# A change to a kernel

A Trainium2 kernel in Tile. Each change is traced through the code before it is run; then its result is given, and at the end why.

## The inputs

From the reference program:

~~~python
D_MODEL = 1024
BATCH = 1
SEQ = 1024
DEPTH = 2
DEC_BATCH = 1
DEC_SEQ = 32
PAST_LEN = 256
CHUNK = 64
N_MIXERS = 2
N_SGU_LAYERS = (DEPTH + 1) // 2
N_POOL_LAYERS = DEPTH // 2
D_SGU = 2 * D_MODEL
SGU_GROUPS = 8
SGU_GROUP_DIM = D_SGU // SGU_GROUPS
SGU_LEN = 128
POOL_WINDOWS = (2, 4, 8, 16)
POOL_GROUPS = len(POOL_WINDOWS)
POOL_GROUP_DIM = D_MODEL // POOL_GROUPS
POOL_MAX_W = max(POOL_WINDOWS)
POOL_STATE = POOL_MAX_W - 1
D_FF = 4 * D_MODEL
N_MOD = 6
EPS = 1e-6
kernel_name = "hybrid_sgu_pool_stream_encoder_step"
_drawn_inputs = setup_inputs
def setup_inputs(seed: int = 0) -> dict:
    key = jax.random.key(seed)
    ks = jax.random.split(key, 20)
    f32 = jnp.float32
    nrm = lambda k, shape, s=1.0: (jax.random.normal(k, shape, f32) * s)
    return {
        "x_prompt": nrm(ks[0], (BATCH, SEQ, D_MODEL)),
        "x_sample": nrm(ks[1], (DEC_BATCH, DEC_SEQ, D_MODEL)),
        "cache_pool": nrm(ks[2], (N_POOL_LAYERS, DEC_BATCH, POOL_STATE, D_MODEL)),
        "c_prompt": nrm(ks[3], (BATCH, D_MODEL)),
        "c_sample": nrm(ks[4], (DEC_BATCH, D_MODEL)),
        "g_norm": 1.0 + nrm(ks[5], (DEPTH, 4, D_MODEL), 0.05),
        "w_ada": nrm(ks[6], (DEPTH, D_MODEL, N_MOD * D_MODEL), 0.5 * D_MODEL ** -0.5),
        "b_ada": nrm(ks[7], (DEPTH, N_MOD * D_MODEL), 0.02),
        "sgu_w_in": nrm(ks[8], (N_SGU_LAYERS, D_MODEL, 2 * D_SGU), D_MODEL ** -0.5),
        "sgu_g_v": 1.0 + nrm(ks[9], (N_SGU_LAYERS, D_SGU), 0.05),
        "sgu_w_s": nrm(ks[10], (N_SGU_LAYERS, SGU_GROUPS, SGU_LEN, SGU_LEN), SGU_LEN ** -0.5),
        "sgu_b_s": 1.0 + nrm(ks[11], (N_SGU_LAYERS, SGU_GROUPS, SGU_LEN), 0.1),
        "sgu_w_out": nrm(ks[12], (N_SGU_LAYERS, D_SGU, D_MODEL), D_SGU ** -0.5),
        "pool_w_grp": nrm(ks[13], (N_POOL_LAYERS, POOL_GROUPS, POOL_GROUP_DIM, POOL_GROUP_DIM), POOL_GROUP_DIM ** -0.5),
        "pool_scale": 1.0 + nrm(ks[14], (N_POOL_LAYERS, D_MODEL), 0.1),
        "ffn_w_up": nrm(ks[15], (DEPTH, D_MODEL, D_FF), D_MODEL ** -0.5),
        "ffn_w_down": nrm(ks[16], (DEPTH, D_FF, D_MODEL), D_FF ** -0.5),
    }
def setup_inputs(seed=0):
    import zlib
    import numpy as np
    out = dict(_drawn_inputs(seed))
    spreads = {}
    factors = {}
    for name, (base, spread) in spreads.items():
        noise = np.random.default_rng([zlib.crc32(name.encode()), seed]).standard_normal(out[name].shape)
        drawn = base * np.exp(spread * noise) if base else spread * noise
        out[name] = __import__('jax').numpy.asarray(drawn.astype(out[name].dtype))
    for name, factor in factors.items():
        out[name] = (out[name] * factor).astype(out[name].dtype)
    return out
~~~

## The kernel

This version passes the check below. Parts that the changes do not touch are left out, as marked.

~~~python
from collections import deque
from contextlib import ExitStack
import concourse.bass as bass
import concourse.tile as tile
from concourse import mybir
from concourse.masks import make_identity
from concourse._compat import with_exitstack
F32 = mybir.dt.float32
F32R = mybir.dt.float32r
AF = mybir.ActivationFunctionType
ALU = mybir.AluOpType
AX = mybir.AxisListType
P = 128
D = 1024
KB = D // P
SEQ = 1024
DEC = 32
SGU = 2048
FF = 4096
EPS = 1e-6
HALO = 16
NV = 2
TILES = [(0, 384, 0), (384, 384, 0), (768, 256, DEC)]
NT = len(TILES)
W_SLOTS = 16
RAW_SLOTS = 3
WINDOWS = (2, 4, 8, 16)
@with_exitstack
def tile_stream_encoder_step(
    ctx: ExitStack,
    tc: tile.TileContext,
    x_prompt,
# ... lines 33 to 40 left out
    sgu_g_v,
    sgu_w_s,
    sgu_b_s,
    sgu_w_out,
    pool_w_grp,
    pool_scale,
    ffn_w_up,
    ffn_w_down,
    y_prompt,
    y_sample,
    state_pool_prompt,
    state_sgu_sample,
    state_pool_sample,
):
    nc = tc.nc
    act = nc.scalar.activation
    mm = nc.tensor.matmul
    time = {"pe": 0.0, "dve": 0.0}
    def tick(us):
        time["pe"] += us
        time["dve"] = max(time["dve"], time["pe"] - 4.0)
    def on_dve(op, fixed, rate):
        def run(out, *args, **kw):
            n = 1
            for k in out.shape[1:]:
                n *= k
            time["dve"] += fixed + n / rate
            return op(out, *args, **kw)
        return run
    tt = on_dve(nc.vector.tensor_tensor, 0.16, 930.0)
    stt = on_dve(nc.vector.scalar_tensor_tensor, 0.16, 840.0)
    ts = on_dve(nc.vector.tensor_scalar, 0.1, 930.0)
    def pool(name, **kw):
        return ctx.enter_context(tc.tile_pool(name=name, bufs=1, reuse_waits="tile", **kw))
    const = pool("const")
    work = pool("work")
    small = pool("small")
    psum = pool("psum", space=bass.MemoryType.PSUM)
    dram = pool("dram", space=bass.MemoryType.DRAM)
    ncol = [p + s for _, p, s in TILES]
    segs = [
        [(0, p, 0)] + ([(p, s, 1)] if s else []) for _, p, s in TILES
    ]
# ... lines 84 to 95 left out
    vecs = [
        (const if i == 1 else small).tile([P, sum(k for _, k in parts)], F32, name=f"vec{i}")
        for i, parts in enumerate(rows)
    ]
    acc = [const.tile([P, KB, HALO + n], F32, name=f"acc{t}") for t, n in enumerate(ncol)]
    xd = [dram.tile([P, KB, n], F32, name=f"xd{t}") for t, n in enumerate(ncol)]
    vd = dram.tile([SEQ + DEC, SGU], F32, name="vd")
    LAST = [(0, 0, P), (P, 0, P), (ncol[-1] - P, P - DEC, DEC)]
    xsd = dram.tile([DEC, KB, P // DEC, ncol[-1]], F32, name="xsd")
    ident = const.tile([P, P], F32, name="ident")
    make_identity(nc, ident)
    onesr = const.tile([P, P], F32R, name="ones")
    one = work.tile([P, 384], F32, tag="c", bufs=3, name="one")
# ... lines 109 to 111 left out
    squares = small.tile([P, DEC], F32, name="squares")
# ... lines 113 to 119 left out
    inv = small.tile([P, 16], F32, name="inv")
    epsT = small.tile([P, 1], F32, name="eps")
# ... lines 122 to 124 left out
    def A(t, kb, c0=0, w=None):
        w = ncol[t] - c0 if w is None else w
        return acc[t][:, kb, HALO + c0 : HALO + c0 + w]
    def room(part, t, name, dtype=F32):
        return work.tile([P, KB, ncol[t]], dtype, tag=f"h{part}{t}", bufs=1, name=name)
    def ps_up(name):
        return psum.tile([P, 512], F32, tag="pu", bufs=2, name=name)
    def ps_dn(name):
        return psum.tile([P, 512], F32, tag="pd", bufs=3, name=name)
    def ps_ms(name):
        return psum.tile([P, 512], F32, tag="pm", bufs=3, name=name)
    def t_m(name):
        return work.tile([P, 384], F32, tag="m", bufs=3, name=name)
    def t_c(name):
        return work.tile([P, 384], F32, tag="c", bufs=3, name=name)
    def t_st(name):
        return small.tile([P, 4], F32, tag="st", bufs=6, name=name)
    def t_x(name, shape):
        return small.tile(shape, F32, tag="x3", bufs=3, name=name)
    def t_raw(name):
        return work.tile([P, 1024], F32, tag="raw", bufs=RAW_SLOTS, name=name)
    vec_rows = [t_m(f"row{i}") for i in range(3)]
    def load_vectors(queue, i, part):
        at = sum(k for _, k in rows[i][: part.start])
        for ap, k in rows[i][part]:
            queue.dma_start(vec_rows[i][at : at + k, :P], ap)
            at += k
    csil = small.tile([P, KB, NV], F32, name="csil")
    csil32 = work.tile([P, NV, 256], F32, tag="aa", bufs=2, name="csil32").rearrange(
        "p v (k m) -> p (v k) m", m=32
    )[:, 0:KB, :]
    def turn_conditions():
        raw = vec_rows[2]
        nc.vector.memset(csil32, 0.0)
        act(out=raw[0:16, P : 2 * P], in_=raw[0:16, :P], func=AF.Silu)
        act(out=raw[0:16, 2 * P : 2 * P + 1], in_=epsT[0:16, :], func=AF.Abs_reciprocal_sqrt)
        pt = ps_ms("csilT")
        nc.tensor.transpose(pt[:, 0:16], raw[0:16, P : 2 * P], ident[0:16, 0:16])
        nc.vector.tensor_copy(csil, pt[:, 0:16].rearrange("p (v k) -> p k v", v=NV))
        nc.vector.tensor_copy(csil32[:, :, 0:NV], csil)
    def turn_vector(i):
        raw, v = vec_rows[i], vecs[i]
        n = v.shape[1]
        pt = ps_ms("rowT")
        nc.tensor.transpose(pt[:, :n], raw[:n, :P], ident[:n, :n])
        nc.vector.tensor_copy(v, pt[:, :n])
    gT = vecs[0]
# ... lines 172 to 174 left out
    def g_of(l, f):
        return gT[:, (l * 4 + f) * 8 : (l * 4 + f) * 8 + 8]
    ssx = small.tile([P, 9], F32, name="ssx")
    nc.vector.memset(ssx, 1.0)
    shift = small.tile([P, 2, 2, KB, NV], F32, name="shift")
    coef = small.tile([P, 2, 4, NV, KB], F32, name="coef")
    stream = []
    witem = {}
    def add_w(key, ap, shape):
        stream.append(("w", key, ap, shape))
    def add_ada(l, j):
        sl, q = j // 2, j % 2
        ada_last[(l, sl)] = len(stream)
        stream.append(
            (
                "ada",
                (l, sl, q),
                w_ada[l][q * 512 : (q + 1) * 512, sl * 256 : (sl + 1) * 256].rearrange(
# ... lines 193 to 211 left out
    def add_x(b):
        if b < 8:
            ap = x_prompt[0, b * P : (b + 1) * P, :]
        else:
            ap = x_sample[0]
        stream.append(("x", b, ap, None))
    def v_item(p, q):
        return (
            ("v", p, q),
            sgu_w_in[0][q * 256 : (q + 1) * 256, SGU + p * 512 : SGU + (p + 1) * 512].rearrange(
                "(k p) f -> p k f", p=P
            ),
            (2, 512),
        )
    def w_vpiece(p):
        for q in range(4):
            add_w(*v_item(p, q))
# ... lines 229 to 273 left out
    def some_ada(n):
        for _ in range(min(n, len(rest))):
            add, l, j = rest.pop(0)
            add(l, j)
# ... lines 278 to 285 left out
    for j in range(8):
        add_ada(0, j)
    first_ada = len(stream)
    for b in range(6, 9):
        add_x(b)
# ... lines 291 to 300 left out
        w_groups(n)
        if n < 2:
            some_ada(8)
    for n, (l, c, tiles) in enumerate(passes):
        w_chunk(n)
        if l == 0:
            some_ada(12 if len(tiles) > 1 else 4 if c in (4, 5) and tiles == every[:1] else 0)
        elif len(tiles) > 1:
            some_ada(4)
    some_ada(99)
    worder = [s[1] for s in stream if s[0] == "w"]
    wpos = {k: i for i, k in enumerate(worder)}
    wdone = set()
    raws = {}
    loads = {}
    state = {"issued": 0, "next": 0, "raw": 0, "used": 0, "folds": 0, "early": 0}
    deferred = []
    def in_raw(k):
        kind, key = stream[k][:2]
        return kind != "x" and not (kind == "ada" and k < first_ada)
    junk = room("l", NT - 1, "xsq")
    x_room = {}
    x_rows = {}
    def x_place(b):
        if b == 0:
            x_room["x"] = room("h", 1, "x_rows0")
        elif b in (3, 6):
            x_room["x"] = room("h", NT - 1, f"x_rows{b}")
        if b == 5:
            r = work.tile([P, 1024], F32, tag="W", bufs=W_SLOTS, name="x_rows5")
            return r.rearrange("p (k n) -> p k n", n=P)
        if b == 8:
            return junk[:, :, P : 2 * P]
        at = b % 3 * D
        flat = x_room["x"].rearrange("p k n -> p (k n)")
        return flat[:, at : at + D].rearrange("p (k n) -> p k n", n=P)
    def issue():
        while state["issued"] < len(stream):
            k = state["issued"]
            kind, key, ap, shape = stream[k]
            if k < first_ada and (kind == "ada" or key == 5):
                if state["early"] == W_SLOTS // 2:
                    return
                state["early"] += 1
            if in_raw(k):
                if state["raw"] == RAW_SLOTS:
                    return
                state["raw"] += 1
                r = t_raw(f"raw{k}")
            elif kind == "x":
                r = x_place(key)
            else:
                r = work.tile([P, 1024], F32, tag="W", bufs=W_SLOTS, name=f"raw{k}")
            if kind == "x":
                nr = P if key < 8 else DEC
                i = nc.sync.dma_start(
                    r[:nr], ap.rearrange("t (k n) -> t k n", n=P)
                )
            else:
                i = nc.sync.dma_start(r.rearrange("p (a b) -> p a b", a=shape[0]), ap)
            raws[k] = r
            loads[key] = i.ins
            state["issued"] += 1
    def do_w(key, r):
        wh = work.tile([P, 1024], F32R, tag="W", bufs=W_SLOTS, name="wh_" + "_".join(map(str, key)))
        wl = work.tile([P, 1024], F32R, tag="W", bufs=W_SLOTS, name="wl_" + "_".join(map(str, key)))
        act(out=wh, in_=r, func=AF.Copy)
        witem[key] = (wh, wl)
        if key[:2] == ("v", 0):
            def low():
                tt(out=wl, in0=r, in1=wh.bitcast(F32), op=ALU.subtract)
                state["raw"] -= 1
                issue()
            late_lo.append(low)
# ... lines 375 to 396 left out
    def gather(name, parts):
        pa = ps_ms(name)
        for a, x in enumerate(parts):
            n = x.shape[1] * x.shape[2]
# ... lines 401 to 411 left out
    def do_ada_pe(l, sl, q, r):
        if q == 0:
            ada_acc[0] = ps_ms(f"ada{l}_{sl}")
        pa = ada_acc[0]
        for c in range(4):
# ... lines 417 to 428 left out
        nc.vector.transpose(out=s[:, :256], in_=pa[:, :256])
        def fold():
            x = s[:, :256].rearrange("p (h a j) -> p a h j", h=2, a=4)
            pb = gather(f"adat{l}_{sl}", [x[:, a, :, 0:NV] for a in range(4)])
            ada_finish(
                l, sl // 4, 2 * (sl % 4), pb[:, : 2 * NV].rearrange("p (k v) -> p k v", v=NV)
            )
        pe_folds.append(fold)
    def do_ada(l, sl, q, r, w):
        nq = w // 128
        if q == 0:
            aas = [
                work.tile([P, 512], F32, tag="aa", bufs=2, name=f"aa{l}_{sl}_{w}_{i}")
# ... lines 442 to 444 left out
            ada_acc["tiles"] = aas
# ... lines 446 to 459 left out
        if i == 0:
            ada_acc["sums"] = small.tile([P, NV, DEC], F32, tag="sums", bufs=2, name=f"sums{l}_{which}")
        sums = ada_acc["sums"]
        for j, x in enumerate(ada_acc["tiles"]):
            time["dve"] += 0.1 + 512 / 930.0
            nc.vector.transpose(out=r[:, j * 512 : (j + 1) * 512], in_=x)
        nb = w // DEC
        time["dve"] += 0.1 + 2 * w / 930.0
        nc.vector.tensor_reduce(
            out=sums[:, :, i * nb : (i + 1) * nb],
# ... lines 470 to 473 left out
        if i < ns - 1:
            return
        state["folds"] += 1
        def fold():
            state["folds"] -= 1
            x = sums.rearrange("p v (k a) -> p a v k", a=4)
            pa = gather(f"ada{l}_{which}", [x[:, a] for a in range(4)])
            ada_finish(l, which, 0, pa[:, : NV * KB].rearrange("p (v k) -> p k v", v=NV))
        defer(fold, fold_lag[0])
    fold_lag = [3.0]
    def defer(step, us=None):
        at = 0.0 if us is None else max(time["pe"], time["dve"]) + us
        deferred.append((at, step))
    def run_deferred(force=False):
        n = len(deferred)
        while n > 0 and (force or deferred[0][0] <= time["pe"]):
            deferred.pop(0)[1]()
            n -= 1
    def x_squares(b):
        r = x_rows[b]
        nr = P if b < 8 else DEC
        act(
            out=junk[:nr, :, :P],
            in_=r[:nr],
            func=AF.Square,
            accum_out=ssx[:nr, b : b + 1],
        )
    def x_turn(b):
        r = x_rows[b]
        t = min(b // 3, 2)
        c0 = (b - 3 * t) * P
        nr = P if b < 8 else DEC
        for half in range(2):
            pt = ps_ms(f"xT{b}_{half}")
            for i in range(4):
                k = half * 4 + i
                nc.tensor.transpose(
                    pt[:, i * nr : (i + 1) * nr], r[:nr, k, :], ident[:nr, :nr]
                )
            dst = acc[t][:, half * 4 : half * 4 + 4, HALO + c0 : HALO + c0 + nr]
            src = pt[:, : 4 * nr].rearrange("p (a b) -> p a b", a=4)
            if half == 0 or b == 0:
                nc.vector.tensor_copy(dst, src)
            else:
                act(out=dst, in_=src, func=AF.Copy)
    def do_x(b, r):
        x_rows[b] = r
    def stream_ready():
        k = state["next"]
        if k >= len(stream):
            return False
        if stream[k][0] == "w":
            i = wpos[stream[k][1]] - W_SLOTS // 2
            return i < 0 or worder[i] in wdone
        return True
    def stream_step():
        k = state["next"]
        kind, key, ap, shape = stream[k]
        issue()
        run_deferred(force=folds_hold(kind, key))
        r = raws.pop(k)
        if kind == "w":
            do_w(key, r)
        elif kind == "wide":
            do_ada(*key, r, 512)
        elif kind == "ada":
            if k < first_ada:
                do_ada_pe(*key, r)
            else:
                do_ada(*key, r, 256)
        else:
            do_x(key, r)
        state["next"] += 1
        if k < first_ada and (kind == "ada" or key == 5):
            state["early"] -= 1
        if in_raw(k) and not (kind == "w" and key[:2] == ("v", 0)):
            state["raw"] -= 1
        issue()
    def folds_hold(kind, key):
        if kind not in ("ada", "wide"):
            return False
        ns = 4 if kind == "ada" else 2
        return key[2] == 0 and key[1] % ns == 0 and state["folds"] > 1
    def stream_waits():
        kind, key = stream[state["next"]][:2]
        if kind == "w":
            return bool(fillers) and wpos[key] > state["used"] + 5 and time["dve"] > time["pe"] + 1.0
        if folds_hold(kind, key):
            return True
        return kind in ("ada", "wide") and time["dve"] > time["pe"] + 0.5
    def need_w(key):
        state["used"] = max(state["used"], wpos[key])
        while key not in witem:
            assert stream_ready(), key
            stream_step()
        return witem[key]
    def need_ada(l, which):
        k = max(ada_last[(l, which * 4 + i)] for i in range(4))
        while state["next"] <= k:
            assert stream_ready()
            stream_step()
        run_deferred(True)
        run_deferred(True)
    def w_finish(key):
        wdone.add(key)
# ... lines 579 to 581 left out
    def pull(force=False):
        def open_(f):
            return force or gates.get(f[0], 0.0) <= time["pe"]
        if sticky:
            f = sticky[-1]
            if not open_(f):
                return False
            sticky.pop()
        else:
            f = next((f for f in list(fillers)[:2] if open_(f)), None)
            if f is None:
                return False
        try:
            step = next(f[1])
        except StopIteration:
            fillers.remove(f)
            return True
        if step is True:
            sticky.append(f)
        elif step is not False:
            gates[f[0]] = max(time["pe"], time["dve"]) + step
        return True
    def weave(streams=1):
        if streams:
            n = 0
            run_deferred()
            while n < streams and stream_ready() and not stream_waits():
                stream_step()
                n += 1
        while time["dve"] < time["pe"] and fillers:
            if not pull():
                break
    def finish(tag):
        while any(f[0] == tag for f in fillers):
            pull(True)
    def diagonals(t, r0, blk, dg, tag):
        pb = ps_ms(f"pb_{tag}")
        for b, (c0, w) in enumerate(blk):
            act(out=dg[:w, c0 : c0 + w], in_=ident[:w, :w], func=AF.Copy, scale=r0[:w, b : b + 1])
        for b, (c0, w) in enumerate(blk):
            mm(pb[:, c0 : c0 + w], ones[:w, :], dg[:w, c0 : c0 + w], start=True, stop=True)
        return pb
    def roots(r0, ms, q, ss):
        ts(ms, ss, 1.0 / D, EPS, op0=ALU.mult, op1=ALU.add)
        act(out=r0, in_=ms, func=AF.Abs_reciprocal_sqrt)
        tt(out=q, in0=r0, in1=r0, op=ALU.mult)
        stt(out=q, in0=q, scalar=-0.5, in1=ms, op0=ALU.mult, op1=ALU.mult)
        stt(out=r0, in0=q, scalar=1.5, in1=r0, op0=ALU.add, op1=ALU.mult)
    def spread(t, ss, tag, out, dg):
        npr, nsm = TILES[t][1], TILES[t][2]
        blk = [(c * P, P) for c in range(npr // P)] + ([(npr, nsm)] if nsm else [])
        nb = len(blk)
        ms, r0, q = t_st(f"ms_{tag}"), t_st(f"r0_{tag}"), t_st(f"q_{tag}")
        roots(r0[:, :nb], ms[:, :nb], q[:, :nb], ss[:, :nb])
        yield False
        out.append(diagonals(t, r0, blk, dg, tag))
        yield False
    class Stat:
        def __init__(self, t, tag, split=True):
            self.t, self.tag, self.n, self.split = t, tag, ncol[t], split
        def square(self, k, src=None):
# ... lines 643 to 651 left out
            if w == 1:
                for j in [k - 1] if k < 7 else [6, 7] if self.split else [6]:
                    if j == 1 and not self.split:
                        stt(
                            out=sq[:, 0, :],
# ... lines 657 to 670 left out
            if k + w == KB and self.split:
                self.parts = [
                    work.tile([P, 384], F32R, tag=g, bufs=3, name=f"s{g}_{self.tag}") for g in "cm"
# ... lines 674 to 684 left out
        def finish(self, out):
            n = self.n
            yield 1.2
            pn = ps_ms(f"pn_{self.tag}")
            for i, x in enumerate(self.parts):
                mm(pn[:, :n], onesr, x[:, :n], start=i == 0, stop=i == 1)
            tick(0.4)
            q = t_m(f"q_{self.tag}")[:, :n]
            r = work.tile([P, 384], F32, tag="rr", bufs=2, name=f"r_{self.tag}")[:, :n]
# ... lines 694 to 700 left out
    def residual(st, l, cf, tag, out, store=True, stat=True):
# ... lines 702 to 704 left out
        def load(k2):
            xos[k2] = t_x(f"xo_{tag}_{k2}", [P, 2, n])
            nc.sync.dma_start(xos[k2], xd[t][:, 2 * k2 : 2 * k2 + 2, :])
        got = []
        yield from st.finish(got)
# ... lines 710 to 732 left out
        if store:
            nc.sync.dma_start(xd[t], acc[t][:, :, HALO:])
        out.append(st2)
    def modulate(st, l, cf, sh, keep=False):
        t = st.t
        got = []
        yield from st.finish(got)
        yield from apply(t, l, cf, sh, got[0])
    def apply(t, l, cf, sh, r, keep=False):
        if not (keep and t < NT - 1):
            hh[t] = room("h", t, f"hh{l}_{cf}_{t}", F32R)
            hl[t] = room("l", t, f"hl{l}_{cf}_{t}", F32R)
# ... lines 745 to 774 left out
    def first_norm(t):
        n = ncol[t]
        nb = 3
        cp = t_c(f"r_h0_{t}")
        got = []
        yield from spread(t, ssx[:, 3 * t : 3 * t + nb], f"h0_{t}", got, cp)
        act(out=cp[:, :n], in_=got[0][:, :n], func=AF.Copy)
        yield "statistics"
        yield from apply(t, 0, 0, 0, cp, keep=True)
    def scaled(t, ks, c0, w):
        if hh[t] is None:
            hh[t] = room("h", t, f"hx_{t}", F32R)
            hl[t] = room("l", t, f"lx_{t}", F32R)
        for k in ks:
            act(
                out=hh[t][:, k, c0 : c0 + w],
                in_=A(t, k, c0, w),
                func=AF.Copy,
                scale=coef[:, 0, 0, 0, k : k + 1],
            )
        for k in ks:
            stt(
                out=hl[t][:, k, c0 : c0 + w],
                in0=A(t, k, c0, w),
                scalar=coef[:, 0, 0, 0, k : k + 1],
                in1=hh[t][:, k, c0 : c0 + w].bitcast(F32),
                op0=ALU.mult,
                op1=ALU.subtract,
            )
    def full(t):
        cp = t_c(f"r_h0_{t}")
        pb = diagonals(t, rv[:, 3 * t : 3 * t + 3], [(c * P, P) for c in range(3)], cp, f"h0_{t}")
        act(out=cp[:, : ncol[t]], in_=pb[:, : ncol[t]], func=AF.Copy)
        yield False
        yield from apply(t, 0, 0, 0, cp, keep=True)
    def products(ps, n, terms):
        last = len(terms) - 1
        tick(3 * len(terms) * (0.004 + n / 2265.0))
        for i, (wh, wl, rh, rl) in enumerate(terms):
            mm(ps[:, :n], wh, rh, start=i == 0, stop=False)
            mm(ps[:, :n], wh, rl, start=False, stop=False)
            mm(ps[:, :n], wl, rh, start=False, stop=i == last)
    rv = small.tile([P, 9], F32, name="rv")
    rms = small.tile([P, 9, 2], F32, name="rms")
    bias = []
    early_vt = {}
    ssqv = small.tile([P, 9, 4], F32, name="ssqv")
    nc.vector.memset(ssqv, 1.0)
    def v_mm(ps, p, b, ks):
        if b < 8:
            t, c0, m = min(b // 3, 2), (b - 3 * min(b // 3, 2)) * P, P
        else:
            t, c0, m = 2, 256, DEC
        for k in ks:
            wh, wl = need_w(("v", p, k // 2))
            o = (k % 2) * 512
            if b == 8:
                a = hs[k // 4][:, k % 4, :]
                tick(0.46)
                mm(ps[: 2 * m, :], a, wh[:, o : o + 512], start=k == 0, stop=False)
                mm(ps[: 2 * m, :], a, wl[:, o : o + 512], start=False, stop=k == KB - 1)
                if k % 2 == 1:
                    w_finish(("v", p, k // 2))
                continue
            tick(0.69)
            a_h = hh[t][:, k, c0 : c0 + m]
            a_l = hl[t][:, k, c0 : c0 + m]
            mm(ps[:m, :], a_h, wh[:, o : o + 512], start=k == 0, stop=False)
            mm(ps[:m, :], a_h, wl[:, o : o + 512], start=False, stop=False)
            mm(ps[:m, :], a_l, wh[:, o : o + 512], start=False, stop=k == KB - 1)
    def v_end(ps, p, b):
        m = P if b < 8 else DEC
        vt = early_vt.pop(b) if p == 0 and b in early_vt else t_x(f"vt{p}_{b}", [P, 512])
        z = ps
        if p == 0 and b < 3:
            tt(out=vt, in0=vt, in1=bias[0], op=ALU.add)
            z = vt
            ps = bias[1]
        elif p == 0 and b < 6:
            stt(out=vt, in0=ps, scalar=rv[:, b : b + 1], in1=bias[0], op0=ALU.mult, op1=ALU.add)
            z = vt
        elif b == 8:
            act(out=vt[:m, :], in_=ps[m : 2 * m, :], func=AF.Copy)
            tt(out=vt[:m, :], in0=vt[:m, :], in1=ps[:m, :], op=ALU.add)
            z = vt
        act(out=vt[:m, :], in_=z[:m, :], func=AF.Gelu_apprx_tanh)
        act(out=ps[:m, :], in_=vt[:m, :], func=AF.Square, accum_out=ssqv[:m, b, p : p + 1])
        nc.sync.dma_start(vd[b * P : b * P + m, p * 512 : (p + 1) * 512], vt[:m, :])
    def statistics(h):
        while next(h) != "statistics":
            pass
    def stream_to(kind, key):
        k = max(i for i, s in enumerate(stream) if s[0] == kind and s[1] == key)
        while state["next"] <= k:
            stream_step()
        run_deferred()
    early_ps = [(ps_dn if b < 3 else ps_up)(f"pv0_{b}") for b in range(5)]
    h2 = first_norm(NT - 1)
    def early_mm(bs, ks, second):
        for b in bs:
            t, c0 = b // 3, b % 3 * P
            for k in ks:
                wh, wl = witem[("v", 0, k // 2)]
                tick(0.23 if second else 0.46)
                a_h, a_l = hh[t][:, k, c0 : c0 + P], hl[t][:, k, c0 : c0 + P]
                w = slice(k % 2 * 512, k % 2 * 512 + 512)
                for a in (a_h,) if second else (a_h, a_l):
                    mm(
                        early_ps[b],
                        a,
                        (wl if second else wh)[:, w],
                        start=k == 0 and a is a_h and not second,
                        stop=k == KB - 1 and second,
                    )
    def early_end(bs):
        for b in bs:
            v_end(early_ps[b], 0, b)
    def slice_(sl):
        stream_to("ada", (0, sl, 1))
    def fold():
        pe_folds.pop(0)()
    def weights(p, q):
        stream_to("w", ("v", p, q))
    def shift_products():
        x = shift[:, 0, 0, :, 0]
        parts_of_shift = small.tile([P, KB, 2], F32R, name="parts_of_shift")
        act(out=parts_of_shift[:, :, 0], in_=x, func=AF.Copy)
        tt(
            out=parts_of_shift[:, :, 1],
            in0=x,
            in1=parts_of_shift[:, :, 0].bitcast(F32),
            op=ALU.subtract,
        )
        prow = ps_dn("prow")
        for k in range(KB):
            for w in witem[("v", 0, k // 2)]:
                mm(
                    prow[0:2, :],
                    parts_of_shift[:, k, :],
                    w[:, k % 2 * 512 : k % 2 * 512 + 512],
                    start=k == 0 and w is witem[("v", 0, 0)][0],
                    stop=k == KB - 1 and w is witem[("v", 0, 3)][1],
                )
        row = work.tile([P, 512], F32, tag="aa", bufs=2, name="shift_row")
        act(out=row[0:2, :], in_=prow[0:2, :], func=AF.Copy)
        return row, prow
    def spread_shift(got):
        row, prow = got
        pbias = ps_dn("pbias")
        mm(pbias, ones[0:2, :], row[0:2, :], start=True, stop=True)
        bias.append(work.tile([P, 512], F32, tag="aa", bufs=2, name="shift_rows"))
        act(out=bias[0], in_=pbias, func=AF.Copy)
        bias.append(prow)
    def early_read(b):
        vt = early_vt[b] = t_x(f"vt0_{b}", [P, 512])
        act(out=vt, in_=early_ps[b], func=AF.Copy, scale=rv[:, b : b + 1])
    def roots_of(t):
        c = slice(3 * t, 3 * t + 3)
        roots(rv[:, c], rms[:, c, 0], rms[:, c, 1], ssx[:, c])
    front, rear = (0, 1, 2), (3, 4, 5)
    fresh = onesr.unsqueeze(1).broadcast_to([P, 4, P])
    def warm(n):
        for _ in range(n):
            mm(early_ps[4].rearrange("p (a b) -> p a b", a=4), onesr, fresh, start=True, stop=True)
    with tc.manual_schedule():
# ... lines 940 to 945 left out
        turn_conditions()
        stream_to("x", 0)
        x_turn(0)
        turn_vector(0)
        turn_vector(1)
        slice_(4)
        warm(3)
        x_squares(0)
        fold()
        warm(3)
        weights(0, 0)
        scaled(0, (0, 1), 0, P)
        early_mm((0,), (0, 1), False)
        late_lo.pop()()
        early_mm((0,), (0, 1), True)
        stream_to("x", 2)
        x_turn(1)
        x_turn(2)
        scaled(0, (0, 1), P, 2 * P)
        slice_(5)
        early_mm((1, 2), (0, 1), False)
        fold()
        early_mm((1, 2), (0, 1), True)
        load_vectors(nc.gpsimd, 2, slice(2, 4))
        weights(0, 1)
        scaled(0, (2, 3), 0, 3 * P)
        early_mm(front, (2, 3), False)
        late_lo.pop()()
        slice_(6)
        early_mm(front, (2, 3), True)
        fold()
        weights(0, 2)
        scaled(0, (4, 5), 0, 3 * P)
        early_mm(front, (4, 5), False)
        late_lo.pop()()
        x_squares(1)
        x_squares(2)
        early_mm(front, (4, 5), True)
        stream_to("x", 5)
        x_turn(3)
        x_turn(4)
        slice_(7)
        x_turn(5)
        fold()
        weights(0, 3)
        scaled(0, (6, 7), 0, 3 * P)
        x_squares(3)
        early_mm(front, (6, 7), False)
        late_lo.pop()()
        scaled(1, (0, 1), 0, 3 * P)
        x_squares(4)
        x_squares(5)
        early_mm(front, (6, 7), True)
        roots_of(0)
        slice_(0)
        early_ps.append(ps_ms("pv0_5"))
        early_mm(rear, (0, 1), False)
        fold()
        f0 = full(0)
        next(f0)
        for b in front:
            early_read(b)
        early_mm(rear, (0, 1), True)
        scaled(1, (2, 3), 0, 3 * P)
        slice_(1)
        early_mm(rear, (2, 3), False)
        fold()
        next(f0)
        early_mm(rear, (2, 3), True)
        scaled(1, (4, 5), 0, 3 * P)
        slice_(2)
        early_mm(rear, (4, 5), False)
        fold()
        next(f0)
        early_mm(rear, (4, 5), True)
        scaled(1, (6, 7), 0, 3 * P)
        stream_to("x", 8)
        weights(1, 0)
        slice_(3)
        early_mm(rear, (6, 7), False)
        fold()
        next(f0)
        row = shift_products()
        weights(1, 1)
        early_mm(rear, (6, 7), True)
        next(f0)
        spread_shift(row)
        weights(1, 2)
        roots_of(1)
        turn_vector(2)
        x_turn(6)
        weights(1, 3)
        ps = ps_dn("pv1_0")
        v_mm(ps, 1, 0, range(KB))
        for b in front:
            early_end((b,))
        x_turn(7)
        x_turn(8)
        f1 = full(1)
        next(f1)
        early_end((3,))
        v_end(ps, 1, 0)
        ps = ps_dn("pv1_1")
        v_mm(ps, 1, 1, range(KB))
        next(f1)
        early_end((4,))
        next(f1)
        early_end((5,))
        v_end(ps, 1, 1)
        for b in (6, 7, 8):
            x_squares(b)
        ps = ps_dn("pv1_2")
        v_mm(ps, 1, 2, range(KB))
        next(f1)
        next(f1)
        next(h2)
        v_end(ps, 1, 2)
        statistics(h2)
        for _ in h2:
            pass
    hs = []
    for half in range(2):
        x = work.tile([P, 384], F32R, tag="rr", bufs=2, name=f"hs{half}")[:, : 8 * DEC].rearrange(
            "p (k n) -> p k n", k=4
        )
        ks = slice(4 * half, 4 * half + 4)
        nc.vector.tensor_copy(x[:, :, 0:DEC], hh[NT - 1][:, ks, 256 : 256 + DEC])
        nc.vector.tensor_copy(x[:, :, DEC:], hl[NT - 1][:, ks, 256 : 256 + DEC])
        hs.append(x)
    def v_rms(t):
        c = slice(3 * t, 3 * t + 3)
        x, m, q = rv[:, c], rms[:, c, 0], rms[:, c, 1]
        nc.vector.tensor_reduce(out=x, in_=ssqv[:, c, :], op=ALU.add, axis=AX.X)
        ts(m, x, 1.0 / SGU, EPS, op0=ALU.mult, op1=ALU.add)
        act(out=x, in_=m, func=AF.Sqrt)
        nc.vector.reciprocal(out=x, in_=x)
        tt(out=q, in0=x, in1=x, op=ALU.mult)
        stt(out=q, in0=q, scalar=-0.5, in1=m, op0=ALU.mult, op1=ALU.mult)
        stt(out=x, in0=q, scalar=1.5, in1=x, op0=ALU.add, op1=ALU.mult)
    v_order = [(1, b) for b in range(3, 6)] + [(p, b) for p in range(2) for b in range(6, 9)]
    v_order += [(p, b) for p in range(2, 4) for b in range(9)]
    time["dve"] = time["pe"] + 8.0
    for p, b in v_order:
        ps = ps_dn(f"pv{p}_{b}")
        v_mm(ps, p, b, range(KB))
        v_end(ps, p, b)
        if p == 2 and b < NT:
            with tc.issue_after(loads[("v", 2, 3)]):
                nc.sync.dma_start(xd[b], acc[b][:, :, HALO:])
        if p == 3 and b % 3 == 2:
            v_rms(b // 3)
        weave()
    def sgu_state():
        for q in range(4):
            vs = t_x(f"vst{q}", [P, 512])
            nc.sync.dma_start(vs[:DEC, :], vd[SEQ : SEQ + DEC, q * 512 : (q + 1) * 512])
            gb = t_x(f"gvb{q}", [P, 512])
            nc.sync.dma_start(
                gb[:DEC, :], sgu_g_v[0, q * 512 : (q + 1) * 512].partition_broadcast(DEC)
            )
            stt(
                out=vs[:DEC, :],
                in0=vs[:DEC, :],
                scalar=rv[:DEC, 8:9],
                in1=gb[:DEC, :],
                op0=ALU.mult,
                op1=ALU.mult,
            )
            nc.sync.dma_start(state_sgu_sample[0, 0, :, q * 512 : (q + 1) * 512], vs[:DEC, :])
            yield False
    fillers.append(("state", sgu_state()))
    fold_lag[0] = 0.3
    pending = []
    def flush():
        while pending:
            pending.pop(0)()
    def t_hid(kind, name):
        return work.tile([P, 384], F32R, tag="h" + kind, bufs=5, name=name)
    def split(dst_hi, dst_lo, src, n):
        act(out=dst_hi[:, :n], in_=src[:, :n], func=AF.Copy)
        tt(out=dst_lo[:, :n], in0=src[:, :n], in1=dst_hi[:, :n].bitcast(F32), op=ALU.subtract)
    def accumulate(t, d, ps, first):
        n = ncol[t]
        if first:
            act(out=A(t, d), in_=ps[:, :n], func=AF.Copy)
        else:
            tt(out=A(t, d), in0=A(t, d), in1=ps[:, :n], op=ALU.add)
    def up_terms(wkey, t):
        wh, wl = need_w(wkey)
        return [
            (wh[:, k * P : (k + 1) * P], wl[:, k * P : (k + 1) * P], hh[t][:, k, :], hl[t][:, k, :])
            for k in range(KB)
        ]
    sgu_stack = ExitStack()
    sgu = sgu_stack.enter_context(tc.tile_pool(name="sgu", bufs=1, reuse_waits="tile"))
    def sgu_group(g):
        wt = sgu.tile([P, P], F32, tag="wt", bufs=2, name=f"wt{g}")
        bb = sgu.tile([P, P], F32, tag="bs", bufs=2, name=f"bs{g}")
        with tc.issue_after(loads[("v", 2, 3)]):
            nc.sync.dma_start(wt, sgu_w_s[0, g])
            nc.scalar.dma_start(bb, sgu_b_s[0, g].partition_broadcast(P))
        def turn():
            pt = ps_ms(f"wsT{g}")
            nc.tensor.transpose(pt[:, :P], wt, ident)
            nc.vector.tensor_copy(wt, pt[:, :P])
            nc.vector.memset(wt[64:P, 0:64], 0.0)
        return wt, bb, [turn]
    def sgu_item(p, t, mix, after):
        gs, tiles = mixes[p]
        last = t == tiles[-1]
        n = ncol[t]
        col0, npr, nsm = TILES[t]
        nch = npr // P
        hid = []
        vls, wrs = {}, {}
        def inputs(g):
            vl = vls[g] = t_x(f"vl{g}_{t}", [P, 3, 256])
            nc.sync.dma_start(
                vl[:, :nch, :],
                vd[col0 : col0 + npr, g * 256 : (g + 1) * 256].rearrange("(c p) d -> p c d", p=P),
            )
            if nsm:
                nc.gpsimd.memset(vl[:, nch, :], 0.0)
                nc.sync.dma_start(
                    vl[:nsm, nch, :], vd[SEQ : SEQ + nsm, g * 256 : (g + 1) * 256]
                )
        def factors(g):
            wt, _, turn = mix[g]
            while turn:
                turn.pop()()
            wr = wrs[g] = t_m(f"wr{g}_{t}")
            for c in range(nch):
                b = col0 // P + c
                ts(wr[:, c * P : (c + 1) * P], wt, rv[:, b : b + 1], None, op0=ALU.mult)
            if nsm:
                nc.vector.memset(wr[:, npr : npr + nsm], 0.0)
                ts(wr[:nsm, npr : npr + nsm], wt[:nsm, :nsm], rv[:nsm, 8:9], None, op0=ALU.mult)
        us = []
        def up(g, k):
            if k == 0:
                inputs(g)
            ps = ps_up(f"pu{g}_{t}_{k}")
            products(ps, n, up_terms(("u", p, g, k), t))
            if k == 0:
                factors(g)
            if last:
                w_finish(("u", p, g, k))
            u = t_m(f"u{g}_{t}_{k}")
            act(out=u[:, :n], in_=ps[:, :n], func=AF.Gelu_apprx_tanh)
            us.append(u)
        def gate(g):
            vl, wr, bb = vls[g], wrs[g], mix[g][1]
            sps = []
            tick(0.48 * nch + 0.2)
            for k in range(2):
                sp = ps_dn(f"psp{g}_{t}_{k}")
                sps.append(sp)
                for c in range(nch):
# ... lines 1204 to 1218 left out
            for k, sp in enumerate(sps):
                f = 2 * g + k
                s = t_c(f"s{g}_{t}_{k}")
                stt(
                    out=s[:, :npr].rearrange("p (c j) -> p c j", j=P),
                    in0=sp[:, :npr].rearrange("p (c j) -> p c j", j=P),
                    scalar=gvT[:, f : f + 1],
                    in1=bb.unsqueeze(1).broadcast_to([P, nch, P]),
                    op0=ALU.mult,
                    op1=ALU.add,
                )
                if nsm:
                    stt(
                        out=s[:, npr : npr + nsm],
                        in0=sp[:, npr : npr + nsm],
                        scalar=gvT[:, f : f + 1],
                        in1=bb[:, :nsm],
                        op0=ALU.mult,
                        op1=ALU.add,
# ... lines 1238 to 1242 left out
        def down():
            for d in range(KB):
                ps = ps_dn(f"po{gs[0]}_{t}_{d}")
                terms = []
                for j, (a, b) in enumerate(hid):
# ... lines 1248 to 1251 left out
                accumulate(t, d, ps, gs[0] == 0)
                if d == 0 and after is not None:
                    st = Stat(t, f"rs_{t}")
                if after is not None:
                    st.square(d)
                if last and d % 4 == 3:
                    for g in gs:
                        w_finish(("o", p, g, d // 4))
                weave(d % 2)
            if after is not None:
                after(st)
        for j in range(4):
# ... lines 1264 to 1270 left out
    def ffn_item(p, t, after):
        l, c, tiles = passes[p]
        last = t == tiles[-1]
        n = ncol[t]
        hid = []
        def up(j):
            ps = ps_up(f"pf{l}_{c}_{t}_{j}")
            products(ps, n, up_terms(("up", p, j), t))
            if last:
                w_finish(("up", p, j))
            r = t_m(f"r{l}_{c}_{t}_{j}")
            act(out=r[:, :n], in_=ps[:, :n], func=AF.Relu)
            a, b = t_hid("h", f"fh{l}_{c}_{t}_{j}"), t_hid("l", f"fl{l}_{c}_{t}_{j}")
            act(out=r[:, :n], in_=r[:, :n], func=AF.Square)
            split(a, b, r, n)
            hid.append((a, b))
        def down():
            for d in range(KB):
                ps = ps_dn(f"pg{l}_{c}_{t}_{d}")
                wh, wl = need_w(("dn", p, d // 2))
                terms = []
# ... lines 1292 to 1296 left out
                accumulate(t, d, ps, c == 0)
                if d == 0 and after is not None:
                    st = Stat(t, f"rf{l}_{t}", l == 0 or t < NT - 1)
                if after is not None:
                    st.square(d)
                    if l == 1 and t == NT - 1:
                        scale_last(d)
                        if d in (2, 4, 6):
                            turn_last(d - 2)
                            turn_last(d - 1)
                if last and d % 2 == 1:
                    w_finish(("dn", p, d // 2))
                weave(d % 2)
            if after is not None:
                after(st)
        for j in range(4):
# ... lines 1313 to 1318 left out
    def scale_last(d):
        t = NT - 1
        if d == 0:
            last_ps["x"], last_ps["raw"] = (
                room(part, 0, f"xlast_{part}").rearrange("p k n -> p (k n)").rearrange(
                    "p (b d) -> p b d", d=D
# ... lines 1325 to 1328 left out
            for i, (c0, r0, nr) in enumerate(LAST):
                for r1 in range(r0, r0 + nr, DEC):
                    nc.sync.dma_start(
                        last_ps["raw"][r1 : r1 + DEC, i, :].rearrange("p (m n) -> p m n", n=DEC),
                        src[:, :, c0 + r1 : c0 + r1 + DEC],
                    )
        if d in (3, 4, 5):
            i, r0, nr = d - 3, LAST[d - 3][1], LAST[d - 3][2]
            nc.vector.transpose(
                out=last_ps["x"][r0 : r0 + nr, i, :], in_=last_ps["raw"][r0 : r0 + nr, i, :]
            )
        for c0, w, v in segs[t]:
            a = A(t, d, c0, w)
            act(out=a, in_=a, func=AF.Copy, scale=coef[:, 1, 3, v, d : d + 1])
    def turn_last(d):
        half = d // 4
        for i, (c0, _, _) in enumerate(LAST):
            if d % 4 == 0:
                take = ps_up if half == 0 and i < 2 else (ps_ms if half == 0 or i < 2 else ps_dn)
                last_ps[(i, half)] = take(f"yT{i}_{half}")
            nc.tensor.transpose(
                last_ps[(i, half)][:, (d % 4) * P : (d % 4 + 1) * P], A(NT - 1, d, c0, P), ident
            )
    def mix_to_ffn(st, l):
        t = st.t
        out = []
        need_ada(l, 2)
        yield from residual(st, l, 1, f"r1_{l}_{t}", out)
        if l == 1 and t == NT - 1:
            for q in range(P // DEC):
                nc.sync.dma_start(xsd[:, :, q, :], acc[t][DEC * q : DEC * (q + 1), :, HALO:])
        need_ada(l, 4)
        yield from modulate(out[0], l, 2, 3)
    def to_ffn0(st):
        fillers.append((f"ffn0_{st.t}", mix_to_ffn(st, 0)))
    for p, (gs, tiles) in enumerate(mixes):
# ... lines 1365 to 1370 left out
    def to_pool(st):
# ... lines 1372 to 1374 left out
        def run():
# ... lines 1376 to 1490 left out
            for g in range(4):
# ... lines 1492 to 1495 left out
                else:
                    wg = late.tile([P, 2, 256], F32, tag="wg", bufs=1, name=f"wg{t}_{g}")
# ... lines 1498 to 1510 left out
    def run_ffn(l, after):
        for p, (pl, c, tiles) in enumerate(passes):
            if pl != l:
                continue
            for t in tiles:
                if c == 0:
                    if any(f[0] == f"ffn{l}_{t}" for f in fillers):
                        flush()
                    finish(f"ffn{l}_{t}")
                ffn_item(p, t, after if c == 7 else None)
    run_ffn(0, to_pool)
    def to_out(st):
# ... lines 1523 to 1527 left out
        if nsm:
            blocks.append((npr, nsm, y_sample[0]))
        def last():
            turn_last(KB - 2)
            pn = ps_dn("pn_last")
# ... lines 1533 to 1591 left out
_INS = [
# ... lines 1593 to 1596 left out
_OUTS = [
# ... lines 1598 to 1603 left out
def kernel(**inputs):
# ... lines 1605 to 1612 left out
    arrays, args = {}, []
    for name in _INS:
        a = _np.ascontiguousarray(inputs[name])
        arrays[f"in_{name}_dram"] = a
        args.append(
            nc.dram_tensor(
# ... lines 1619 to 1621 left out
    for i, (shape, dtype) in enumerate(_OUTS):
        dt = _mybir.dt.from_np(_np.dtype(dtype))
        args.append(nc.dram_tensor(f"out_{i}_dram", shape, dt, kind="ExternalOutput").ap())
# ... lines 1625 to 1629 left out
~~~

## The check

Each version is built for the chip and then run in the instruction-level simulator with its race detector on. The run must end, and the outputs must be finite and agree with the reference within bounds. A version can fail by a data race, a semaphore race, a deadlock, NaN or inf, wrong values, a read of memory that it has not written, or a refusal by the build. The simulator fills memory that was never written with NaN and refuses most reads of bytes that still belong to an earlier tile. Tile gives a tile its slot at its first write; tiles of one tag take their slots in the order in which the code first writes them, while other ready work may be reordered; a deadlock over slots is found when the kernel is built.

## Change 1, to the kernel above

~~~diff
--- before.py
+++ after.py
@@ -53,7 +53,9 @@
     state_pool_sample,
 ):
     nc = tc.nc
-    act = nc.scalar.activation
+    last = {}
+    def act(**kw):
+        last["act"] = nc.scalar.activation(**kw).ins
     mm = nc.tensor.matmul
     time = {"pe": 0.0, "dve": 0.0}
     def tick(us):
@@ -65,7 +67,7 @@
             for k in out.shape[1:]:
                 n *= k
             time["dve"] += fixed + n / rate
-            return op(out, *args, **kw)
+            last["dve"] = op(out, *args, **kw).ins
         return run
     tt = on_dve(nc.vector.tensor_tensor, 0.16, 930.0)
     stt = on_dve(nc.vector.scalar_tensor_tensor, 0.16, 840.0)
@@ -313,7 +315,7 @@
     wdone = set()
     raws = {}
     loads = {}
-    state = {"issued": 0, "next": 0, "raw": 0, "used": 0, "folds": 0, "early": 0}
+    state = {"issued": 0, "next": 0, "raw": 0, "used": 0, "folds": 0, "early": 0, "squared": False}
     deferred = []
     def in_raw(k):
         kind, key = stream[k][:2]
@@ -326,10 +328,7 @@
             x_room["x"] = room("h", 1, "x_rows0")
         elif b in (3, 6):
             x_room["x"] = room("h", NT - 1, f"x_rows{b}")
-        if b == 5:
-            r = work.tile([P, 1024], F32, tag="W", bufs=W_SLOTS, name="x_rows5")
-            return r.rearrange("p (k n) -> p k n", n=P)
-        if b == 8:
+        if b in (5, 8):
             return junk[:, :, P : 2 * P]
         at = b % 3 * D
         flat = x_room["x"].rearrange("p k n -> p (k n)")
@@ -338,7 +337,9 @@
         while state["issued"] < len(stream):
             k = state["issued"]
             kind, key, ap, shape = stream[k]
-            if k < first_ada and (kind == "ada" or key == 5):
+            if kind == "x" and key > 5 and not state["squared"]:
+                return
+            if k < first_ada and kind == "ada":
                 if state["early"] == W_SLOTS // 2:
                     return
                 state["early"] += 1
@@ -544,7 +545,7 @@
         else:
             do_x(key, r)
         state["next"] += 1
-        if k < first_ada and (kind == "ada" or key == 5):
+        if k < first_ada and kind == "ada":
             state["early"] -= 1
         if in_raw(k) and not (kind == "w" and key[:2] == ("v", 0)):
             state["raw"] -= 1
@@ -905,7 +906,7 @@
             in1=parts_of_shift[:, :, 0].bitcast(F32),
             op=ALU.subtract,
         )
-        prow = ps_dn("prow")
+        prow = ps_ms("prow")
         for k in range(KB):
             for w in witem[("v", 0, k // 2)]:
                 mm(
@@ -920,7 +921,7 @@
         return row, prow
     def spread_shift(got):
         row, prow = got
-        pbias = ps_dn("pbias")
+        pbias = ps_ms("pbias")
         mm(pbias, ones[0:2, :], row[0:2, :], start=True, stop=True)
         bias.append(work.tile([P, 512], F32, tag="aa", bufs=2, name="shift_rows"))
         act(out=bias[0], in_=pbias, func=AF.Copy)
@@ -969,6 +970,7 @@
         load_vectors(nc.gpsimd, 2, slice(2, 4))
         weights(0, 1)
         scaled(0, (2, 3), 0, 3 * P)
+        x_squares(1)
         early_mm(front, (2, 3), False)
         late_lo.pop()()
         slice_(6)
@@ -976,91 +978,91 @@
         fold()
         weights(0, 2)
         scaled(0, (4, 5), 0, 3 * P)
+        x_squares(2)
         early_mm(front, (4, 5), False)
         late_lo.pop()()
-        x_squares(1)
-        x_squares(2)
+        weights(0, 3)
+        slice_(7)
         early_mm(front, (4, 5), True)
         stream_to("x", 5)
         x_turn(3)
+        fold()
         x_turn(4)
-        slice_(7)
+        scaled(0, (6, 7), 0, 3 * P)
         x_turn(5)
-        fold()
-        weights(0, 3)
-        scaled(0, (6, 7), 0, 3 * P)
-        x_squares(3)
         early_mm(front, (6, 7), False)
         late_lo.pop()()
         scaled(1, (0, 1), 0, 3 * P)
-        x_squares(4)
-        x_squares(5)
+        slice_(0)
         early_mm(front, (6, 7), True)
+        for b in rear:
+            x_squares(b)
+        state["squared"] = True
         roots_of(0)
-        slice_(0)
+        fold()
+        slice_(1)
         early_ps.append(ps_ms("pv0_5"))
         early_mm(rear, (0, 1), False)
-        fold()
         f0 = full(0)
         next(f0)
         for b in front:
             early_read(b)
+        fold()
         early_mm(rear, (0, 1), True)
         scaled(1, (2, 3), 0, 3 * P)
-        slice_(1)
+        slice_(2)
         early_mm(rear, (2, 3), False)
         fold()
         next(f0)
         early_mm(rear, (2, 3), True)
         scaled(1, (4, 5), 0, 3 * P)
-        slice_(2)
+        slice_(3)
+        stream_to("x", 8)
+        weights(1, 0)
         early_mm(rear, (4, 5), False)
         fold()
         next(f0)
         early_mm(rear, (4, 5), True)
         scaled(1, (6, 7), 0, 3 * P)
-        stream_to("x", 8)
-        weights(1, 0)
-        slice_(3)
+        weights(1, 1)
         early_mm(rear, (6, 7), False)
-        fold()
         next(f0)
-        row = shift_products()
-        weights(1, 1)
+        weights(1, 2)
         early_mm(rear, (6, 7), True)
         next(f0)
+        roots_of(1)
+        weights(1, 3)
+        f1 = full(1)
+        next(f1)
+        ps = [ps_dn(f"pv1_{b}") for b in range(3)]
+        v_mm(ps[0], 1, 0, range(KB))
+        next(f1)
+        next(f1)
+        row = shift_products()
         spread_shift(row)
-        weights(1, 2)
-        roots_of(1)
-        turn_vector(2)
-        x_turn(6)
-        weights(1, 3)
-        ps = ps_dn("pv1_0")
-        v_mm(ps, 1, 0, range(KB))
+        v_end(ps[0], 1, 0)
+        v_mm(ps[1], 1, 1, range(KB))
+        next(f1)
+        next(f1)
         for b in front:
             early_end((b,))
+        v_end(ps[1], 1, 1)
+        x_turn(6)
+        v_mm(ps[2], 1, 2, range(KB))
+        for b in (6, 7, 8):
+            x_squares(b)
         x_turn(7)
         x_turn(8)
-        f1 = full(1)
-        next(f1)
         early_end((3,))
-        v_end(ps, 1, 0)
-        ps = ps_dn("pv1_1")
-        v_mm(ps, 1, 1, range(KB))
-        next(f1)
+        v_end(ps[2], 1, 2)
+        turn_vector(2)
         early_end((4,))
-        next(f1)
         early_end((5,))
-        v_end(ps, 1, 1)
-        for b in (6, 7, 8):
-            x_squares(b)
-        ps = ps_dn("pv1_2")
-        v_mm(ps, 1, 2, range(KB))
-        next(f1)
-        next(f1)
+        ps = ps_dn("pv1_3")
+        v_mm(ps, 1, 3, range(KB))
         next(h2)
-        v_end(ps, 1, 2)
         statistics(h2)
+        v_end(ps, 1, 3)
         for _ in h2:
             pass
     hs = []
@@ -1082,7 +1084,10 @@
         tt(out=q, in0=x, in1=x, op=ALU.mult)
         stt(out=q, in0=q, scalar=-0.5, in1=m, op0=ALU.mult, op1=ALU.mult)
         stt(out=x, in0=q, scalar=1.5, in1=x, op0=ALU.add, op1=ALU.mult)
-    v_order = [(1, b) for b in range(3, 6)] + [(p, b) for p in range(2) for b in range(6, 9)]
+    behind = ExitStack()
+    for e in ("act", "dve"):
+        behind.enter_context(tc.issue_after(last[e]))
+    v_order = [(1, b) for b in range(4, 6)] + [(p, b) for p in range(2) for b in range(6, 9)]
     v_order += [(p, b) for p in range(2, 4) for b in range(9)]
     time["dve"] = time["pe"] + 8.0
     for p, b in v_order:
@@ -1095,6 +1100,7 @@
         if p == 3 and b % 3 == 2:
             v_rms(b // 3)
         weave()
+    behind.close()
     def sgu_state():
         for q in range(4):
             vs = t_x(f"vst{q}", [P, 512])
@@ -1143,7 +1149,7 @@
         bb = sgu.tile([P, P], F32, tag="bs", bufs=2, name=f"bs{g}")
         with tc.issue_after(loads[("v", 2, 3)]):
             nc.sync.dma_start(wt, sgu_w_s[0, g])
-            nc.scalar.dma_start(bb, sgu_b_s[0, g].partition_broadcast(P))
+            nc.sync.dma_start(bb, sgu_b_s[0, g].partition_broadcast(P))
         def turn():
             pt = ps_ms(f"wsT{g}")
             nc.tensor.transpose(pt[:, :P], wt, ident)
~~~

### Trace

1. The diff, in order.
- `act` becomes a function recording `last["act"]`; `on_dve` records `last["dve"]`; both now return None.
- `state` gains `"squared"`.
- `x_place`: block 5 moves from a tag "W" tile to `junk[:, :, P : 2 * P]`, the columns block 8 also uses.
- `issue`: blocks above 5 are held until `state["squared"]`; key 5 leaves the `early` count here and in `stream_step`.
- `prow` and `pbias` move from tag "pd" to tag "pm" (3 banks each).
- The manual schedule is reordered: squares, slices, folds, `f0`/`f1` advances, `pv1_0..2` taken together, `pv1_3` added, `v_end` and `early_end` regrouped (tag "x3").
- `v_order` drops (1, 3); it runs inside `tc.issue_after` of the last act and DVE instructions.
- The `bb` load moves from the scalar queue to the sync queue.

2. Wrappers. Does a caller need the return value or positional arguments? Every printed `act(` call uses keywords only, and no printed line uses the result of `act`, `tt`, `stt` or `ts`. `last = t == tiles[-1]` in `sgu_item` and `ffn_item` and `def last()` in `to_out` are local to their functions, so the outer dict survives. The `*args` path still passes through. Closed.

3. Block 5 in `junk`. The shape is [128, 8, 288], since `ncol[2]` = 256 + 32; columns 128 to 255 exist. `x_squares` writes `junk[:nr, :, :P]`, columns 0 to 127, so it does not hit block 5. Block 8's load overwrites block 5. Its readers are `x_turn(5)` and `x_squares(5)`, both traced before `state["squared"] = True`, and `issue` returns for key 8 until then. Tile orders the overwrite after those readers. Closed by `if kind == "x" and key > 5 and not state["squared"]`.

4. Can the new hold leave an item unissued at `raws.pop(k)`? Before the flag, the furthest request is `slice_(0)`. `add_ada(0, j)` for j = 0..7 gives slices 0 to 3, and `first_ada` is taken before blocks 6 to 8 are added, so slice 0 lies ahead of block 6. `stream_to("x", 8)` comes after the flag. Closed.

5. Rooms. `x_rows6` takes tag "hh2" from `x_rows3`, which serves blocks 3 and 4; their turns and squares precede the flag. `hx_1` takes "hh1" from `x_rows0` at `scaled(1, (0, 1), ...)`; squares 1 and 2 were moved ahead of it, and the turns are earlier too. Both releases come from earlier code.

6. Tag "W", 16 slots. Piece 0 holds 4 pairs, 8 tiles; early slices are capped at 8. `weights(1, 0)` to `weights(1, 3)` add 8 tiles, after `slice_(3)` has consumed the last early slice. That totals 16.
The low parts: `late_lo.pop()()` for q = 2 runs before `weights(0, 3)` appends the next one, so `wl` of q = 2 exists at `early_mm(front, (4, 5), True)`.

7. Coefficients. Slice 7's `fold()` stands after `x_turn(3)` and before `scaled(0, (6, 7), 0, 3 * P)`. `scaled(1, (0, 1), ...)` follows `x_turn(5)`, so `acc[1]` columns 0 to 383 are written. `f0` and `f1` each receive five `next` calls, as before. `ada_finish` and `apply` are partly left out.

8. PSUM "pd", 3 banks. `pv0_0..2` are last read in `early_read`; `v_end` for b < 3 replaces `ps` with `bias[1]` before touching it. So `pv1_0..2` get banks, and `pv1_3` follows `v_end(ps[0], 1, 0)`.
PSUM "pm": `pv0_5` is held to `early_end((5,))`, and `prow` is held to the front `early_end` calls because `bias[1]` is the target of the Square. One bank remains for `pbias`, which is read at once. `x_turn(6)` comes after `prow` is finished. No circle here.

9. Tag "x3", 3 slots: `return small.tile(shape, F32, tag="x3", bufs=3, name=name)`. Do the regrouped `v_end` calls fit?
- `early_read(0)`, `early_read(1)` and `early_read(2)` each do `vt = early_vt[b] = t_x(f"vt0_{b}", [P, 512])` and write it with `act`. All three slots are taken.
- These tiles are next used in `early_end((b,))`: `vt = early_vt.pop(b) if p == 0 and b in early_vt`, then the `tt` with `bias[0]`, the Gelu, the Square, and the store to `vd`. Each slot is free only after that store.
- The old code ran `for b in front: early_end((b,))` before any other `v_end`.
- The new code has `spread_shift(row)`, then `v_end(ps[0], 1, 0)`, and later the loop over `front`. With p = 1 the else branch runs: `t_x("vt1_0", [P, 512])`, first written by `act(out=vt[:m, :], in_=z[:m, :], func=AF.Gelu_apprx_tanh)`.
- That is a fourth "x3" tile while three are held, and no holder's final reader has been traced yet.

10. Does anything free a slot earlier? Between `early_read` and this `v_end`, the printed uses of `early_vt` are none. The printed `t_x` calls elsewhere belong to `residual`, `sgu_state` and `sgu_item`, all later. `apply` is partly left out; it could only take slots, not end the lives of `vt0_0..2`, since their readers stand in the later loop.

11. Could the front ends be issued ahead of the blocked Gelu? The block is under `with tc.manual_schedule():`, whose name and use indicate that the written order is the schedule. The Gelu of `vt1_0` and the Gelu of `vt0_0` are both ScalarE work, and the Trainium skill on PSUM states that the ScalarE queue is strict FIFO. The first waits for `vt0_0` to be released; that release needs the second, behind it in the queue. The wait is circular. A reordering inside this block would avoid it, as nothing in `early_end((0,))` needs `vt1_0`.

12. The remaining places. `v_order` omits (1, 3) because `pv1_3` is done by hand with `v_mm` and `v_end`. `hs` is still built before the b = 8 entries. `issue_after` adds order behind instructions already traced, so it points backwards. `bb` on the sync queue is a plain load, legal for that queue.

13. Weighing. The stream hold, the shared `junk` columns, the W slots and both PSUM tags close. The "x3" count does not: three tiles held, a fourth wanted ahead of the readers that would release any of them. It does not depend on timing, only on the written order being kept. The forecast is a slot deadlock, found while the kernel is built.

Verdict before the run: it deadlocks (chance of passing: 10 in 100).

### Result

The version deadlocked.

~~~text
DeadlockException: Deadlock detected!
Tile raw36_1136 (needed by I-1137, InstDMACopy from kernel.py::361) is waiting for a slot of tag 'raw' of pool 'work' (bufs=3); all of that tag's slots are held by raw33_674, raw34_700, raw35_725.
Tile vt1_0_805 (needed by I-806, InstActivation from kernel.py::58) is waiting for a slot of tag 'x3' of pool 'small' (bufs=3); all of that tag's slots are held by vt0_0_548, vt0_1_550, vt0_2_552.
Tile xT6_1_871 (needed by I-872, InstMatmult from kernel.py::511) is waiting for a slot of tag 'pm' of pool 'psum' (bufs=3); all of that tag's slots are held by prow_782, pv0_5_526, xT6_0_865.
If the tiles on a line above must be live at the same time, raise bufs= for their tag or give some of them another tag.
  line 1631, in kernel: with _tile.TileContext(nc) as tc:
~~~

## Trying a fix

Steps 9 and 11 found it: the message's vt1_0_805 is the fourth "x3" tile, vt0_0_548, vt0_1_550 and vt0_2_552 its holders. The pm line, with prow_782 unfinished, and the raw line likely follow. `v_end(ps[0], 1, 0)` must stand behind the front `early_end` loop.

~~~diff
--- before.py
+++ after.py
@@ -1041,5 +1041,4 @@
         row = shift_products()
         spread_shift(row)
-        v_end(ps[0], 1, 0)
         v_mm(ps[1], 1, 1, range(KB))
         next(f1)
@@ -1047,4 +1046,5 @@
         for b in front:
             early_end((b,))
+        v_end(ps[0], 1, 0)
         v_end(ps[1], 1, 1)
         x_turn(6)
~~~

The front ends and their stores now precede `vt1_0`, so each "x3" slot has a releasing reader ahead of its next writer. `prow` ends before `x_turn(6)`. `pv1_0` keeps its bank longer, but `pv1_0` to `pv1_2` fill exactly the three "pd" banks and `pv1_3` comes after all three ends. The remaining risk is a second fault in the reordered rooms, the left-out part of `apply`, or the `issue_after` block, hidden so far by the deadlock. Chance of passing: 77 in 100.

The patched version passed the check.

The run confirms that the build no longer deadlocks and that the version passes in the simulator; the patched version was not run on a chip. The patch cures the fault, but "must stand behind the front `early_end` loop" is too strong: one released `vt0` tile suffices. In the written order it gives up draining `pv1_0` before `v_mm(ps[1], 1, 1, range(KB))`. Moving the front loop up to stand right behind `spread_shift(row)` would also put the releasing readers first; that was not run. "The raw line likely" rests on left-out lines.

## Why change 1 failed

The rule is that the first write of a fourth tile of a three-slot tag can go ahead only where the last use of one of the three held tiles does not itself wait for that write. Here the Gelu of `vt1_0` and the Gelu and Square of each front end are all ScalarE work, so one front end has to be written before `v_end(ps[0], 1, 0)`. It comes from the slot count in `t_x` and from the order kept under `tc.manual_schedule()`. In the kernel before change 1, `early_end` for all of `front` ran before any other `v_end`.

On a chip. The build stops while the instructions are being ordered, so no program exists and nothing reaches a chip.

The trace in hindsight. The trace's forecast was right, and steps 9 to 11 decided it. Step 11 leaned partly on the name and use of `tc.manual_schedule()`; the result bears out that the written order held. Step 8's "No circle here" holds: the message lists `prow_782` among the holders of "pm", and its last writers are the Squares of the front ends, which stand behind the blocked Gelu. Step 5 is wrong that squares 1 and 2 "were moved ahead of" `scaled(1, (0, 1), 0, 3 * P)`: they stood ahead of it before the change too, and nothing turned on it. Step 7's coefficients rested on left-out parts of `ada_finish` and `apply`, and step 4 on partly left-out stream lines.

To carry over. When a hand-ordered schedule moves a step that first writes a tile of a shared tag, count the tiles of that tag still held there, and, if they fill its slots, check that the last use of one of them does not wait for that step, through its operands or through its engine's queue. A last use written before the step meets this, unless it, or work that it waits for, is itself waiting for a slot that is freed only behind the step.
